# A change to a kernel

A Trainium2 kernel in Tile. Each change is traced through the code before it is run; then its result is given, and at the end why.

## The inputs

From the reference program:

~~~python
D_MODEL = 1024
BATCH = 1
SEQ = 1024
DEPTH = 1
N_META = 16
POOL_WIDTH = D_MODEL // 2
POOL_WINDOWS = (2, 4, 8, 16)
POOL_GROUP = POOL_WIDTH // len(POOL_WINDOWS)
N_HEADS = 8
HEAD_DIM = 64
ATTN_WIDTH = N_HEADS * HEAD_DIM
Q_BLOCK = 128
RMS_EPS = 1e-6
IN_SIZES = (POOL_WIDTH, POOL_WIDTH, ATTN_WIDTH, ATTN_WIDTH, ATTN_WIDTH, ATTN_WIDTH, N_HEADS, D_MODEL, D_MODEL)
N_IN = 2 * POOL_WIDTH + 4 * ATTN_WIDTH + N_HEADS + 2 * D_MODEL
kernel_name = "gated_pool_forgetting_attn_hybrid"
_drawn_inputs = setup_inputs
def setup_inputs(seed: int = 0) -> dict:
    key = jax.random.key(seed)
    ks = jax.random.split(key, 12)
    f0 = sum(IN_SIZES[:6])
    x = jax.random.normal(ks[0], (BATCH, SEQ, D_MODEL), jnp.float32)
    meta_tokens = jax.random.normal(ks[1], (N_META, D_MODEL), jnp.float32)
    norm_g = 1.0 + 0.02 * jax.random.normal(ks[2], (DEPTH, D_MODEL), jnp.float32)
    w_in = jax.random.normal(ks[3], (DEPTH, D_MODEL, N_IN), jnp.float32) * D_MODEL ** -0.5
    w_in = w_in.at[:, :, f0:f0 + N_HEADS].multiply(0.1)
    b_forget = (jnp.linspace(1.0, 6.0, N_HEADS, dtype=jnp.float32)[None, :]
                + 0.1 * jax.random.normal(ks[4], (DEPTH, N_HEADS), jnp.float32))
    pool_w = jax.random.normal(ks[5], (DEPTH, len(POOL_WINDOWS), POOL_GROUP, POOL_GROUP), jnp.float32) * POOL_GROUP ** -0.5
    pool_scale = 1.0 + 0.1 * jax.random.normal(ks[6], (DEPTH, POOL_WIDTH), jnp.float32)
    w_up_pool = jax.random.normal(ks[7], (DEPTH, POOL_WIDTH, D_MODEL), jnp.float32) * POOL_WIDTH ** -0.5
    w_up_attn = jax.random.normal(ks[8], (DEPTH, ATTN_WIDTH, D_MODEL), jnp.float32) * ATTN_WIDTH ** -0.5
    w_out = jax.random.normal(ks[9], (DEPTH, D_MODEL, D_MODEL), jnp.float32) * D_MODEL ** -0.5
    final_norm_g = 1.0 + 0.02 * jax.random.normal(ks[10], (D_MODEL,), jnp.float32)
    return {"x": x, "meta_tokens": meta_tokens, "norm_g": norm_g, "w_in": w_in,
            "b_forget": b_forget, "pool_w": pool_w, "pool_scale": pool_scale,
            "w_up_pool": w_up_pool, "w_up_attn": w_up_attn, "w_out": w_out,
            "final_norm_g": final_norm_g}
def setup_inputs(seed=0):
    import zlib
    import numpy as np
    out = dict(_drawn_inputs(seed))
    spreads = {}
    factors = {'meta_tokens': 5.035, 'norm_g': 6.331, 'final_norm_g': 2.922}
    for name, (base, spread) in spreads.items():
        noise = np.random.default_rng([zlib.crc32(name.encode()), seed]).standard_normal(out[name].shape)
        drawn = base * np.exp(spread * noise) if base else spread * noise
        out[name] = __import__('jax').numpy.asarray(drawn.astype(out[name].dtype))
    for name, factor in factors.items():
        out[name] = (out[name] * factor).astype(out[name].dtype)
    return out
~~~

## The kernel

This version passes the check below. Parts that the changes do not touch are left out, as marked.

~~~python
from contextlib import ExitStack
import concourse.bass as bass
import concourse.tile as tile
from concourse import mybir
from concourse._compat import with_exitstack
from concourse.masks import make_identity
F32 = mybir.dt.float32
F32R = mybir.dt.float32r
AF = mybir.ActivationFunctionType
ALU = mybir.AluOpType
AX = mybir.AxisListType
D = 1024
NM = 16
SEQ = 1024
L = NM + SEQ
KO = D // 128
H = 8
EPS = 1e-6
NEG = -1e30
KB = 128
NB = 9
KS = tuple(min(KB * b, L - KB) for b in range(NB))
OWN = L - KB * (NB - 1)
COL_U, COL_Z, COL_Q, COL_K, COL_V, COL_ZA = 0, 512, 1024, 1536, 2048, 2560
COL_F, COL_GP, COL_GA = 3072, 3080, 4104
PIECES = ((0, 384), (384, 768), (768, 1040))
HROW = 1088
# ... lines 28 to 34 stand in the diff
FIRST = 2200.0
NPH = 3
LAG = 2
NRC = 2
WARM = (4, 0)
def r32(ap):
    return ap.bitcast(F32)
def mm_ns(n):
    return max(n * 0.4219, 107.0)
@with_exitstack
def tile_hybrid_block(ctx, tc, x, meta, norm_g, w_in, b_forget, pool_w, pool_scale,
                      w_up_pool, w_up_attn, w_out, final_g, out):
    nc = tc.nc
    x2 = x.rearrange("b s d -> (b s) d")
    o2 = out.rearrange("b s d -> (b s) d")
    w_in2 = w_in[0].rearrange("(k p) n -> p k n", p=128)
    wup_p = w_up_pool[0].rearrange("(k p) n -> p k n", p=128)
    wup_a = w_up_attn[0].rearrange("(k p) n -> p k n", p=128)
    wout = w_out[0].rearrange("(k p) n -> p k n", p=128)
    PS = bass.MemoryType.PSUM
    def fill_up(pool, name):
        if PADS[name]:
            pool.tile([128, PADS[name] // 4], F32, name=name, bufs=1)
    cst = ctx.enter_context(tc.tile_pool(name="cst", bufs=1))
    HX = ExitStack()
    hp = HX.enter_context(tc.tile_pool(name="hp", bufs=1, side="right"))
    fill_up(cst, "lead")
    wp = ctx.enter_context(tc.tile_pool(name="wp", bufs=2))
    gp = ctx.enter_context(tc.tile_pool(name="gp", bufs=13))
    stg = ctx.enter_context(tc.tile_pool(name="stg", bufs=2))
    sm = ctx.enter_context(tc.tile_pool(name="sm", bufs=2))
    fill_up(sm, "rest")
    A = ExitStack()
    ap_ = A.enter_context(tc.tile_pool(name="ap", bufs=1))
    at_ = A.enter_context(tc.tile_pool(name="at", bufs=1))
    dr = ctx.enter_context(tc.tile_pool(name="dr", bufs=1, space=bass.MemoryType.DRAM))
# ... lines 71 to 94 left out
    negc = at_.tile([KB, NB, H], F32, name="negc")
    psc = cst.tile([128, 4], F32, name="psc")
    bfb = at_.tile([128, H], F32, name="bfb")
    def after(ins, prev):
        tc.add_manual_dep(ins.ins, prev.ins.name,
                          mybir.DependencyInfo(mybir.DependencyClass.NoSync, mybir.DependencyReason.DATA),
                          reason="order")
    def behind(ins, prev):
        tc.add_manual_dep(ins.ins, prev.ins.name,
                          mybir.DependencyInfo(mybir.DependencyClass.Sync, mybir.DependencyReason.DATA),
                          reason="wait")
    def rstd_of(ss):
        n = ss.shape[0]
        r = sm.tile([128, 1], F32, name="rstd", bufs=4)
        nc.gpsimd.tensor_scalar(r[:n], ss, EPS, None, op0=ALU.add)
        nc.gpsimd.tensor_tensor(r[:n], r[:n], epsp[:n], op=ALU.pow)
        return r
    hx = [[hp.tile([128, 4, HROW], F32R, name=f"{n}{j}")[:, :, :L] for n in ("hh", "hl")] for j in range(2)]
    hh4, hl4 = [list(t) for t in zip(*hx)]
    hh = [hh4[k // 4][:, k % 4, :] for k in range(KO)]
    hl = [hl4[k // 4][:, k % 4, :] for k in range(KO)]
    def pool_tt(out, x, y, op):
        for c in range(0, out.shape[-1], 256):
            ins = nc.gpsimd.tensor_tensor(out[:, c:c + 256], x[:, c:c + 256], y[:, c:c + 256], op=op)
        return ins
    def tt(out, x, y, op, eng):
        if eng is nc.gpsimd:
            pool_tt(out, x, y, op)
        else:
# ... lines 124 to 132 stand in the diff
        return r32(d[c][:, :, 512 * r:512 * r + 512])
    def rows_of(t):
        return t.rearrange("(k p) c -> p k c", p=128)
    puts, held, negs = [], [], []
    def put(dst, src):
        for r in (0, 256):
            puts.append((dst[r:r + 256], src[r:r + 256]))
    def put_g(dst, src):
        put(dst[:, :512], src[0])
        puts.append((dst[:, 512:], src[1]))
    def h_block(blk, k):
        f = ap_.tile([128, 2, 512], F32, name="f", tag="s", bufs=6)
        hi, lo = [hblock(d, blk)[:, k:k + 2] for d in (hh4, hl4)]
        if blk in ("12", "21"):
            nc.vector.scalar_tensor_tensor(f, hi, -1.0, lo, op0=ALU.mult, op1=ALU.subtract)
        else:
            nc.vector.tensor_tensor(f, hi, lo, op=ALU.add)
        nc.sync.dma_start(rows_of(HS[{"12": "C", "21": "X"}.get(blk, blk)])[:, k:k + 2], f)
    def copies(n, prev=None):
        for _ in range(min(n, len(puts))):
            ins = nc.sync.dma_start(*puts.pop(0))
            if prev is not None:
                after(ins, prev)
    put_g(GS[5], GB["12"])
    put_g(GS[1], GB["11"])
    put_g(GS[3], GB["22"])
    put(TD[5], WB["12"])
    put(TD[1], WB["11"])
    put_g(GS[2], GB["11"])
    put(TD[3], WB["22"])
    put(HS["A"], HS["X"])
    put_g(GS[4], GB["21"])
# ... lines 165 to 168 left out
    def w_chunk(col, raw=None, prev=None):
        if raw is None:
            raw = wp.tile([128, KO, 128], F32, name="raw")
            copies(4, nc.sync.dma_start(raw, w_in2[:, :, col:col + 128]))
        hi = wp.tile([128, KO, 128], F32R, name="whi", tag="wh")
        lo = wp.tile([128, KO, 128], F32R, name="wlo", tag="wl")
        for k in range(0, KO, 4):
            ins = nc.scalar.activation(hi[:, k:k + 4], raw[:, k:k + 4], AF.Copy)
            if prev is not None:
                after(ins, prev)
        for k in range(0, KO, 2):
            ins = nc.gpsimd.tensor_tensor(lo[:, k:k + 2], raw[:, k:k + 2], r32(hi[:, k:k + 2]), op=ALU.subtract)
        los.append(ins)
        return hi, lo
    def g_mm3(ps, terms):
# ... lines 184 to 186 left out
        for i, (a, b) in enumerate(seq):
# ... lines 188 to 206 left out
    junk = gp.tile([128, D], F32, name="junk", tag="g")
    def norm_load(i):
        c0 = i * 128
# ... lines 210 to 213 left out
    def norm_stat(xt, n):
        ss = sm.tile([128, 1], F32, name="ss")
        nc.scalar.activation(junk[:n], xt[:n], AF.Square, scale=D ** -0.5, accum_out=ss[:n])
        return rstd_of(ss[:n])
    def norm_scale(xt, n, r):
        for j, (c0, c1) in enumerate(HALVES):
# ... lines 220 to 222 left out
        c0 = i0 * 128
# ... lines 224 to 250 left out
    def alloc_q(p, zero=True):
        for e in range(2):
            QA[p, e] = gp.tile([128, SEQ], F32R, name="qa", tag="g")
            QL[p, e] = gp.tile([128, SEQ], F32R, name="ql", tag="g")
        if zero:
            zero_q(p)
    def alloc_k(p):
        for e in range(2):
            KA[p, e] = gp.tile([128, L], F32R, name="ka", tag="g")
    def keys_of(t0, t1):
        r = [(0, min(t1, SEQ) - t0, t0 + NM)]
        if t1 > SEQ:
            r.append((SEQ - t0, t1 - t0, 0))
        return [(slice(a, b), slice(d, d + b - a)) for a, b, d in r]
    def q_piece(p, w, c0, c1):
        ps = yield from g_proj(w, c0, c1)
        def hi(e, r):
            return nc.scalar.activation(QA[p, e][r, c0:c1], ps[rows(e)[0]], AF.Copy, scale=0.125)
# ... lines 269 to 275 left out
        q_evicts.append(last)
# ... lines 277 to 297 left out
    def v_blocks(p, *blocks):
        pt = (fill_bank() if spare[0] else third(psS, "ps")).rearrange("p (n e d) -> p n e d", e=2, d=64)
        for n, b in enumerate(blocks):
# ... lines 301 to 312 left out
        for c0, c1 in HALVES:
# ... lines 314 to 317 left out
        for c0, c1 in PIECES:
            yield from k_piece(p, w, c0, c1)
    def f_v(p):
        w = w_chunk(COL_V + p * 128)
        VT[p] = gp.tile([128, L], F32, name="vt", tag="g")
        v_alloc(p)
        for c0, c1 in PIECES:
# ... lines 325 to 328 left out
    def piece():
        turn[1] += 1
        if turn[1] % 3:
            return stg.tile([128, 512], F32, name="st")
        return ap_.tile([128, 512], F32, name="st3", tag="neg", bufs=1)
    def f_raw(key, col):
        w = w_chunk(col)
        dt = dr.tile([128, SEQ], F32, name=f"sp_{key[0]}{key[1]}")
        spill[key] = dt
        for c0, c1 in HALVES:
            ps = yield from g_proj(w, c0, c1)
            st = piece()
            evacs.append(nc.scalar.activation(st, ps, AF.Copy))
            stores.append(nc.sync.dma_start(dt[:, c0:c1], st))
    def f_u(g):
        w = w_chunk(COL_U + g * 128, early.get("u"), q_evicts[-2] if "u" in early else None)
        early.pop("u", None)
        dt = dr.tile([128, L], F32, name=f"sp_u{g}")
        spill["u", g] = dt
        for c0, c1 in PIECES:
            ps = yield from g_proj(w, c0, c1)
            st = piece()[:, :c1 - c0]
            nc.scalar.activation(st, ps, AF.Copy)
            for c, d in keys_of(c0, c1):
                last = nc.sync.dma_start(dt[:, d], st[:, c])
            stores.append(last)
    class Fill:
        def __init__(self):
            self.must, self.free, self.debt, self.now, self.cur, self.last = [], [], 0.0, 0, None, None
        def add(self, name, g, gate=0, apart=False):
            self.must.append((name, g, gate, apart))
        def add_free(self, g):
            self.free.append(("free", g, 0, False))
# ... lines 362 to 395 left out
    grow = gp.tile([1, D], F32, name="grow", tag="g")
# ... lines 397 to 404 left out
    for j, (c0, c1) in enumerate(HALVES):
        nc.tensor.matmul(gb[j], r32(onesr)[:1], grow[:, c0:c1], start=True, stop=True)
    warm_up(WARM[1])
    def load_raw(col, pool=None, tag="raw", parts=1):
        raw = (pool or wp).tile([128, KO, 128], F32, name="raw", tag=tag)
        for k in range(0, KO, KO // parts):
            nc.sync.dma_start(raw[:, k:k + KO // parts], w_in2[:, k:k + KO // parts, col:col + 128])
        return raw
    def split_hi(raw, pool, tag):
        hi = pool.tile([128, KO, 128], F32R, name="whi", tag=tag)
        nc.scalar.activation(hi, raw, AF.Copy)
        return hi
    def split_lo(raw, hi, pool, tag):
        lo = pool.tile([128, KO, 128], F32R, name="wlo", tag=tag)
        nc.gpsimd.tensor_tensor(lo, raw, r32(hi), op=ALU.subtract)
# ... lines 420 to 425 left out
    rv = load_raw(COL_V, gp, "g")
# ... lines 427 to 432 left out
    wq = [wp.tile([128, KO, 128], F32R, name=n, tag=t) for n, t in (("whi", "wh"), ("wlo", "wl"))]
# ... lines 434 to 440 left out
    hk_ = split_hi(rk, wp, "wh")
    wk = split_lo(rk, hk_, wp, "wl")
# ... lines 443 to 447 left out
    for t0, t1 in ((0, 256), (256, 512), (512, 768), (768, L)):
        todo += [("q", t0, min(t1, SEQ)), ("k", t0, t1), ("v", t0, t1)]
    blocks = {6: [("11", 0)], 7: [("11", 2), ("12", 0)], 8: [("12", 2), ("22", 0)], 9: [("22", 2)],
              10: [("21", 0)], 11: [("21", 2)]}
    for n, (kind, t0, t1) in enumerate(todo):
# ... lines 453 to 461 left out
        i = {0: 2, 1: 3, 3: 4, 4: 5, 5: 8, 6: 6, 7: 7}.get(n)
        if i is not None:
            norm_t(i, xts[i], ntok(i))
        if n == 0:
            hv_ = split_hi(rv, gp, "g")
            wv = split_lo(rv, hv_, gp, "g")
            VT[0] = gp.tile([128, L], F32, name="vt", tag="g")
            v_alloc(0)
        for blk, k in blocks.get(n, ()):
            h_block(blk, k)
        i = {1: 4, 2: 5, 3: 8, 4: 6, 5: 7}.get(n)
# ... lines 473 to 476 left out
        if n == 4:
            pw = stg.tile([128, 4, 128], F32, name="pw", tag="st")
# ... lines 479 to 506 left out
    def gates():
        fT = gp.tile([16, L], F32, name="fT", tag="g")
        tri = gp.tile([KB, 2, KB], F32, name="tri", tag="g")
# ... lines 510 to 530 left out
        nc.vector.tensor_tensor(z, z, pv[:, :, 1, :], op=ALU.add)
        nc.vector.scalar_tensor_tensor(u, z, -1.0, z, op0=ALU.mult, op1=ALU.max)
        nc.scalar.activation(u, u, AF.Exp, scale=-1.0)
        nc.vector.tensor_scalar(d, u, 1.0, None, op0=ALU.add)
        nc.scalar.activation(lf, d, AF.Ln)
        nc.vector.tensor_scalar(d, d, -1.0, None, op0=ALU.add)
        nc.vector.tensor_scalar(one, d, 0.0, None, op0=ALU.is_equal)
        nc.vector.tensor_tensor(lf, lf, u, op=ALU.mult)
        nc.vector.tensor_tensor(d, d, one, op=ALU.add)
        nc.vector.reciprocal(d, d)
        nc.vector.tensor_tensor(lf, lf, d, op=ALU.mult)
        nc.vector.tensor_tensor(u, u, one, op=ALU.mult)
        nc.vector.tensor_tensor(lf, lf, u, op=ALU.add)
        nc.vector.tensor_scalar(z, z, 0.0, None, op0=ALU.min)
        nc.vector.tensor_tensor(lf, lf, z, op=ALU.subtract)
        nc.vector.tensor_scalar(lf[:, NB - 1, :], lf[:, NB - 1, :], own, None, op0=ALU.mult)
        F.pull(8 * LATENCY)
        pc = psT.tile([128, 512], F32, name="pt")
        lff = lf.rearrange("p b h -> p (b h)")
        nc.tensor.matmul(pc[:KB, :NB * H], tri[:, 0, :], lff, start=True, stop=True)
        nc.tensor.matmul(pc[:KB, 128:128 + NB * H], tri[:, 1, :], lff, start=True, stop=True)
        nc.vector.memset(car[:, 0, :], 0.0)
        for b in range(1, NB):
            nc.vector.tensor_tensor(car[:, b, :], car[:, b - 1, :], pc[:KB, 128 + (b - 1) * H:128 + b * H], op=ALU.add)
        nc.vector.tensor_tensor(negc, car, pc[:KB, :NB * H].rearrange("p (b h) -> p b h", h=H), op=ALU.add)
        F.pull(LATENCY)
    exps, dves = [], []
    sums = dr.tile([16, 128, 16], F32, name="sums")
    accd = dr.tile([128, 16, 512], F32, name="accd")
# ... lines 560 to 566 stand in the diff
        d, r = [t.rearrange("r c -> (r c)").rearrange("(p m) -> p m", m=2048) for t in (dst, src)]
        behind(nc.gpsimd.dma_start(d, r, accum_op=ALU.add, max_dma_last_dim=8192), trs[-1])
    trs = []
    def move(b):
        if b == 2 and held:
            nc.sync.dma_start(*held.pop(0))
        while b == 3 and negs:
            nc.sync.dma_start(*negs.pop(0))
    def add_y(p):
        d, r = spill["y", p][:64], spill["y", p][64:]
        behind(nc.gpsimd.dma_start(d, r, accum_op=ALU.add, max_dma_last_dim=8192), trs[-1])
    def put_b():
        negs.append((HS["B"], HS["A"]))
    SUMS = {
        0: [(add, GS[1], GS[5])],
        1: [(add, GS[3], GS[5])],
        2: [(add, TD[1], TD[5])],
        3: [(add, TD[3], TD[5])],
        4: [(add, HS["X"], HS["11"])],
        5: [(add_y, 0)],
        6: [(add, HS["A"], HS["22"])],
        7: [(add, GS[2], GS[3]), (put_b,)],
        8: [(add, HS["B"], HS["11"])],
        9: [(add_y, 1)],
        10: [(add, HS["C"], HS["B"])],
        11: [(add, GS[4], GS[2])],
        12: [(add, TD[2], TD[3])],
        13: [(add_y, 2)],
        14: [(add, TD[4], TD[2])],
    }
    def sums_of(i):
        for fn, *args in SUMS.get(i, []):
# ... lines 599 to 607 stand in the diff
            self.p, self.e, self.half = p, e, half
            self.q0 = 512 * half
            self.t0 = NM + self.q0
            self.nb = 5 if half == 0 else NB
            self.kb = [KB] * self.nb
            self.c0 = [max(0, b * KB - self.t0) for b in range(self.nb)]
            self.S, self.P = [], {}
        def a_steps(self):
            for b in range(self.nb):
                w = 512 - self.c0[b]
                yield w, 1.04 * w + 70, 2 * mm_ns(w), (lambda b=b: self.qk(b))
        def c_steps(self):
            for b in range(self.nb):
                w = 512 - self.c0[b]
                yield w, 1.75 * w + 130, 2 * mm_ns(w), (lambda b=b: self.soft(b))
        def qk(self, b):
            p, e, q0, t0, kb, c0 = self.p, self.e, self.q0, self.t0, self.kb[b], self.c0[b]
            h = 2 * p + e
            ka, qa, ql = KA[p, e], QA[p, e], QL[p, e]
            d1 = max(0, min(512, b * KB + KB - t0))
            own_keys = b == NB - 1
            if b == 0:
                self.m = psT.tile([KB, 512], F32, name="pt")
            m = self.m
            if b % 2 == 0:
                self.st = ap_.tile([KB, 2, 512], F32, name="S", tag="s", bufs=6)
            s = self.st[:, b % 2, :]
            self.S.append(s)
            ps = third(psS, "ps")
# ... lines 637 to 652 left out
        def maxes(self, extra=0.0, hook=None):
            F.pull(LM1 + extra)
# ... lines 655 to 669 left out
            F.pull(LM2)
        def soft(self, b):
# ... lines 672 to 677 left out
            exps.append(nc.scalar.activation(s[:kb, c0:], s[:kb, c0:], AF.Exp))
# ... lines 679 to 682 left out
            dves.append(nc.vector.tensor_tensor(pl[:kb, c0:], s[:kb, c0:], r32(ph[:kb, c0:]), op=ALU.subtract))
# ... lines 684 to 688 left out
            for c in (range(c0, 512, 256) if b else ()):
                c1 = min(c + 256, 512)
                accs.append(nc.gpsimd.tensor_tensor(acc[:kb, c:c1], (S0 if b == 1 else acc)[:kb, c:c1],
# ... lines 692 to 697 left out
            kb, c0 = self.kb[b], self.c0[b]
            v = V[self.p, self.e][:kb, v_at(b)].rearrange("p j d -> p (j d)")
            nc.tensor.matmul(self.po[:, c0:], v, self.P[b][i][:kb, c0:], start=(b == 0 and i == 0),
                             stop=(b == self.nb - 1 and i == 1))
        def finish(self):
            hr, lr = rows(self.e)
            po, acc = self.po, self.acc
            t = ap_.tile([128, 512], F32, name="t")
            if self.p == 3:
                nc.scalar.activation(t[hr], po[lr], AF.Copy)
                nc.vector.tensor_tensor(t[hr], po[hr], t[hr], op=ALU.add)
            else:
                nc.scalar.activation(t, po, AF.Copy)
            if self.p == 3:
                nc.sync.dma_start(spill["y", 3][hr, self.q0:self.q0 + 512], t[hr])
            else:
                c0 = SEQ * self.e + self.q0
                nc.sync.dma_start(spill["y", self.p][:, c0:c0 + 512], t)
            held.append((accd[:, 4 * self.p + 2 * self.e + self.half], acc))
    def merged(a, c):
        out_ = []
        for lst in (a, c):
            tot = sum(s[0] for s in lst) or 1
            acc = 0.0
            for s in lst:
                out_.append(((acc + 0.5 * s[0]) / tot, s))
                acc += s[0]
        for _, (w, dve, pe, f) in sorted(out_, key=lambda t: t[0]):
# ... lines 726 to 732 stand in the diff
        F.add_free(f_raw(key, cols[key[0]] + 128 * key[1]))
    def pair_fill(p):
        if p < 4:
            F.add(f"q{p}", f_q(p))
            F.add(f"k{p}", f_k(p), apart=True)
            F.add(f"v{p}", f_v(p), 4 * p - 2)
            F.add(f"v{p}", v_blocks(p, 6, 7, 8, 0), 4 * p - 2, apart=True)
    pair_fill(1)
    gates()
    def sums_at(i, tr):
        trs.append(tr)
        sums_of(i)
    units = [Unit(p, e, half) for p in range(4) for e in range(2) for half in range(2)]
    merged(list(units[0].a_steps()), [])
    units[0].maxes(FIRST)
    for i, u in enumerate(units):
        nxt = units[i + 1] if i + 1 < 16 else None
        F.now = i
        if nxt is not None and nxt.p != u.p:
            F.until(f"q{nxt.p}", f"k{nxt.p}")
        merged(list(nxt.a_steps()) if nxt else [], list(u.c_steps()))
        F.pull(LATENCY)
        u.av(u.nb - 2, 0)
        u.av(u.nb - 3, 1)
        F.pull(LATENCY)
        u.av(u.nb - 1, 0)
        u.av(u.nb - 2, 1)
        u.av(u.nb - 1, 1)
# ... lines 761 to 763 left out
        if i == 12:
            g_raw0 = [gp.tile([128, 2, 512], F32, name="graw", tag="g") for _ in range(2)]
            for k in range(2):
                after(nc.sync.dma_start(g_raw0[k], rows_of(GSRC[0][0])[:, 2 * k:2 * k + 2]), stores[-1])
            g_w0 = [[gp.tile([128, 2, 512], F32R, name="gw0", tag="g") for _ in range(2)] for _ in range(2)]
# ... lines 769 to 785 left out
    def btile(name, dt=F32, tag="b"):
        return bp.tile([128, SEQ], dt, name=name, tag=tag, bufs=8)
# ... lines 788 to 792 left out
    def pool_mm(g):
        yh = hq.tile([128, SEQ], F32R, name="yh", tag="w")
        yl = hq.tile([128, SEQ], F32R, name="yl", tag="w")
        plh, pll = chains[g][1:]
        for c0, c1 in HALVES:
# ... lines 798 to 807 left out
    def attn_in(p):
        y = gp.tile([128, SEQ], F32, name="y", tag="g")
        if p == 3:
            nc.sync.dma_start(y, spill["y", p])
        else:
            for e in range(2):
                nc.sync.dma_start(y[rows(e)[0]], spill["y", p][:64, SEQ * e:SEQ * e + SEQ])
        Y[p] = y
    RC = {}
    def rc_in(p):
        RC[p] = rc = gp.tile([128, SEQ], F32, name="rc", tag="g")
        for e in range(2):
            rw = recs.rearrange("(h c) r -> h (c r)", h=H)[4 * e + p:4 * e + p + 1]
            nc.sync.dma_start(rc[rows(e)[0]], rw.to_broadcast([64, SEQ]))
    def attn_norm(p):
        nc.vector.tensor_tensor(Y[p], Y[p], RC[p], op=ALU.mult)
    def attn_out(p):
        nc.vector.tensor_tensor(Y[p], Y[p], za[p], op=ALU.mult)
        yh = hq.tile([128, SEQ], F32R, name="yah", tag="h")
        yl = hq.tile([128, SEQ], F32R, name="yal", tag="h")
        nc.scalar.activation(yh, Y[p], AF.Copy)
        nc.vector.tensor_tensor(yl, Y[p], r32(yh), op=ALU.subtract)
        ya.append((yh, yl))
    def pool_chain(g):
        u = U[g]
# ... lines 833 to 835 left out
        bufs2 = [gp.tile([128, L], F32, name="s2", tag="g") for _ in range(2 if g else 1)]
# ... lines 837 to 849 left out
    def pool_split(g):
        u = chains[g][0]
        plh, pll = [gp.tile([128, SEQ], F32R, name=n, tag="g") for n in ("plh", "pll")]
        nc.scalar.activation(plh, u[:, NM:], AF.Copy)
        nc.vector.tensor_tensor(pll, u[:, NM:], r32(plh), op=ALU.subtract)
        chains[g] += [plh, pll]
# ... lines 856 to 859 left out
    def acc_in(k):
        nc.sync.dma_start(zp[k % 2].rearrange("p (u c) -> p u c", u=2), accd[:, 2 * k:2 * k + 2])
    def acc_sum(k):
        at = zp[2 + k % 2]
        sall = XE[1][:, 0, :256].rearrange("p (u j) -> p u j", j=16)
        nc.vector.transpose(at, zp[k % 2])
        nc.vector.tensor_reduce(sall[:, 2 * k:2 * k + 2].rearrange("p u j -> p (u j)"),
                                at.rearrange("p (j b) -> p j b", b=32), axis=AX.X, op=ALU.add)
        if k + 2 < 8:
            acc_in(k + 2)
        if k == 7:
            nc.sync.dma_start(sums.rearrange("u p j -> p u j"), sall)
    def sums_in():
        for p in range(4):
            nc.sync.dma_start(lall[32 * p:32 * p + 32],
                              sums[4 * p:4 * p + 4].rearrange("u (a r) j -> r u a j", r=32))
    def sums_out():
        nc.vector.tensor_reduce(rall.rearrange("p (u j) -> p u j", u=4), lall.rearrange("p u a j -> p u j a"),
                                axis=AX.X, op=ALU.add)
        nc.vector.reciprocal(rall, rall)
        nc.vector.transpose(fin[:, 320:], rall)
        nc.sync.dma_start(recs.rearrange("(b p) r -> p b r", p=128), rect)
    chains, ya, zp, za = {}, [], {}, {}
    raw_h, op_h, op_w, raw_w = {}, {}, {}, {}
    for n in range(2):
        op_h[n] = [[d[n][:, 2 * k:2 * k + 2, :512] for k in range(2)] for d in (hh4, hl4)]
    room, homes = ["raw", "raw"], {}
    def pairs_in():
# ... lines 888 to 894 stand in the diff
        for k in range(2):
# ... lines 896 to 902 stand in the diff
        if not splits[0]:
            after(ins, evacs[-1])
        if splits[0] % 3 == 2:
            nc.vector.tensor_tensor(op[:, 1], raw, r32(op[:, 0]), op=ALU.subtract)
        else:
            for k in (0, 2):
                nc.gpsimd.tensor_tensor(op[:, 1, k:k + 2], raw[:, k:k + 2], r32(op[:, 0, k:k + 2]), op=ALU.subtract)
        splits[0] += 1
    splits = [0]
    def h_split(n):
        op_h[n] = [[hq.tile([128, 2, 512], F32R, name="gh", tag="h") for _ in range(2)] for _ in range(2)]
        hi, lo = op_h[n]
        for k in range(2):
            nc.scalar.activation(hi[k], raw_h[n][k], AF.Copy, scale=-1.0 if n == 2 else 1.0)
        for k in range(2):
            if n == 2:
                nc.vector.scalar_tensor_tensor(lo[k], raw_h[n][k], -1.0, r32(hi[k]), op0=ALU.mult, op1=ALU.subtract)
            else:
                nc.vector.tensor_tensor(lo[k], raw_h[n][k], r32(hi[k]), op=ALU.subtract)
    def stat(n, i, p, k):
        if n == 0 and i < 4:
            return g_w0[p][k // 2][:, k % 2, i * 128:(i + 1) * 128]
        return op_w[n, i][:, p, k]
# ... lines 926 to 932 stand in the diff
        if i < 4 and n in (0, 2, 5, 6):
            ps = ga_[i]
        else:
            ps = gb_[banks[0] % 4]
            banks[0] += 1
        onto[e] = ps
        m, fresh = 0, i > 3 or n not in (2, 5, 6)
        for p, q in ((0, 0), (0, 1), (1, 0)):
            for k in range(4):
                nc.tensor.matmul(ps, stat(n, i, p, k), op_h[n][q][k // 2][:, k % 2],
                                 start=fresh and m == 0, stop=m == 11, skip_group_check=True)
                m += 1
    def keep(dst, ps):
        evacs.append(nc.scalar.activation(dst, ps, AF.Copy))
    def silu(z, ps, scale=1.0):
        evacs.append(nc.scalar.activation(z, ps, AF.Silu, scale=scale))
    def plus_(dst, ps, a=None):
        return nc.vector.tensor_tensor(dst, ps, dst if a is None else a, op=ALU.add)
    later, due, clock = [], [], [0]
    def defer(k, f):
        due.append((clock[0] + k, f))
    def run_due(x):
        clock[0] = x
        for d in [d for d in due if d[0] <= x]:
            due.remove(d)
            d[1]()
    def g_store(j, half, src):
        later.append((spill["ga", j][:, half], src))
    def g_flush():
        while later:
            nc.sync.dma_start(*later.pop(0))
    def stage():
        return stg.tile([128, 512], F32, name="st")
    def evict(e):
        n, i = e
        ps = onto[e]
        if i < 4:
            if n == 0:
                keep(za[i][:, T0_], ps)
            elif n == 1:
                plus_(za[i][:, T0_], ps)
            elif n == 2:
                keep(zp[i][:, T0_], ps)
            elif n == 3:
                keep(zp[i][:, T1_], ps)
            elif n == 4:
                plus_(zp[i][:, T0_], ps)
                pool_tt(zp[i][:, T0_], zp[i][:, T0_], zp[i][:, T1_], ALU.add)
                defer(3, lambda: silu(zp[i][:, T0_], zp[i][:, T0_], -1.0))
            elif n == 5:
                plus_(zp[i][:, T1_], ps)
                defer(1, lambda: silu(zp[i][:, T1_], zp[i][:, T1_], -1.0))
# ... lines 985 to 997 stand in the diff
            keep(r, ps)
        elif n == 4:
# ... lines 1000 to 1018 stand in the diff
    acc_in(1)
    h_in(2)
    u_in(2)
    run(pool_chain(3))
    M2 = ExitStack()
    M2.enter_context(tc.manual_schedule())
# ... lines 1025 to 1033 stand in the diff
    def open_hq():
        nonlocal hq
        HX.close()
        hq = ctx.enter_context(tc.tile_pool(name="hq", bufs=8, side="right", reuse_waits="tile"))
    def pad_hq():
        hq.tile([128, SEQ], F32, name="wpad", tag="w")
        hq.tile([128, SEQ], F32, name="pad", bufs=1)
    def more_room():
        room.extend(("w", "w"))
        pairs_in()
    def steps_of(g):
        return lambda: next(g, None)
    c2_, c1_ = pool_chain(2), pool_chain(1)
    hq = None
    before = {
        (1, 3): [open_hq, lambda: h_split(2), lambda: pad_hq()],
    }
    extra = {
        (0, 0): [steps_of(c2_), lambda: u_in(1)],
# ... lines 1053 to 1059 stand in the diff
        (1, 5): [lambda: acc_sum(6), lambda: attn_in(1), lambda: h_in(4)],
        (2, 0): [more_room, lambda: acc_sum(7), lambda: h_split(3), sums_in],
        (2, 1): [steps_of(c2_), lambda: attn_in(2)],
        (2, 2): [steps_of(c2_), steps_of(c1_)],
        (2, 3): [steps_of(c1_), lambda: h_in(5)],
        (2, 4): [steps_of(c1_), lambda: attn_in(3)],
        (3, 0): [steps_of(c0_)],
        (3, 1): [lambda: h_split(4), sums_out],
        (3, 2): [steps_of(c0_)],
        (3, 3): [lambda: pool_split(3), lambda: rc_in(0), lambda: rc_in(1)],
        (3, 4): [lambda: h_in(6)],
        (3, 5): [lambda: pool_split(2)],
        (4, 1): [lambda: h_split(5)],
        (4, 2): [lambda: rc_in(2)],
        (4, 3): [lambda: attn_norm(0)],
        (4, 4): [lambda: attn_norm(1)],
        (4, 5): [lambda: pool_split(1), lambda: rc_in(3)],
        (5, 3): [lambda: h_split(6)],
        (5, 2): [lambda: attn_norm(2)],
        (5, 0): [lambda: silu(za[0][:, T0_], za[0][:, T0_])],
        (5, 4): [lambda: attn_norm(3), lambda: silu(za[1][:, T0_], za[1][:, T0_]),
                 lambda: silu(za[2][:, T0_], za[2][:, T0_])],
        (5, 5): [lambda: pool_split(0)],
        (6, 4): [lambda: silu(za[3][:, T0_], za[3][:, T0_])],
    }
# ... lines 1085 to 1105 stand in the diff
    def up_weights(j, a):
        raw = wp.tile([128, 4, 128], F32, name="rawu", tag="raw")
        nc.sync.dma_start(raw, (wup_p, wup_a)[a][:, :, j * 128:(j + 1) * 128])
        wh = wp.tile([128, 4, 128], F32R, name="whu", tag="wh")
        wl = wp.tile([128, 4, 128], F32R, name="wlu", tag="wl")
        last = nc.scalar.activation(wh, raw, AF.Copy)
        if (j, a) == (0, 0):
            for k in (0, 2):
                nc.gpsimd.tensor_tensor(wl[:, k:k + 2], raw[:, k:k + 2], r32(wh[:, k:k + 2]), op=ALU.subtract)
        else:
            nc.vector.tensor_tensor(wl, raw, r32(wh), op=ALU.subtract)
        return wh, wl, last
    def gate_row(j, a):
        t = btile("rl")
        nc.sync.dma_start(t, spill[("gp", "ga")[a], j])
        return t
# ... lines 1122 to 1128 stand in the diff
        if a:
            G[j] = gp.tile([128, SEQ], F32, name="G", tag="g")
        for c0, c1 in HALVES:
            ps = bank()
            run(g_mm3(ps, [(wh[:, k, :], wl[:, k, :], y[k][0][:, c0:c1], y[k][1][:, c0:c1])
                           for k in ((0, 1, 2, 3) if a else (3, 2, 1, 0))]))
            muls.append(nc.vector.tensor_tensor(sg_[:, c0:c1], ps, sg_[:, c0:c1], op=ALU.mult))
            if a:
                nc.vector.tensor_tensor(G[j][:, c0:c1], sg_[:, c0:c1], gt[j][:, c0:c1], op=ALU.add)
        if not a:
            gt[j] = sg_
    ws, rows_ = {}, {}
    run_due(99)
# ... lines 1142 to 1148 stand in the diff
            rows_[n, 0] = gate_row(n, 0)
    g_flush()
    evict((6, 0))
    ws[1, 0] = up_weights(1, 0)
    M2.close()
    W = {}
    T_ = (slice(0, 512), slice(512, 1024))
    WSRC = [WB["11"], WB["21"], TD[2], TD[1], TD[3], WB["22"], TD[4]]
    def w_load(n, h):
        tag, bufs = ("xe", 2) if (2 * n + h) % 8 > 5 else ("y", 6)
        W[n, h] = bp.tile([128, 2, 512], F32, name="W", tag=tag, bufs=bufs)
        return nc.sync.dma_start(W[n, h], WSRC[n].rearrange("(k p) c -> p k c", p=128)[:, 2 * h:2 * h + 2])
    def wk(n, k):
        return W[n, k // 2][:, k % 2, :]
    def operand(tag):
        return [[hq.tile([128, 2, 512], F32R, name="op" + tag, tag=tag) for _ in range(2)] for _ in range(2)]
    def pick(op_, k, n):
        return op_[n][k // 2][:, k % 2, :]
    def split_op(op_, k, src, neg=False):
        h_ = pick(op_, k, 0)
        if neg:
            nc.scalar.activation(h_, src, AF.Copy, scale=-1.0)
            return nc.vector.scalar_tensor_tensor(pick(op_, k, 1), src, -1.0, r32(h_), op0=ALU.mult, op1=ALU.subtract)
        nc.scalar.activation(h_, src, AF.Copy)
        return nc.vector.tensor_tensor(pick(op_, k, 1), src, r32(h_), op=ALU.subtract)
    X3 = [gp.tile([128, 2, 512], F32, name="X3", tag="g") for _ in range(2)]
    def side(d, k, blk):
        r, c = {"11": (0, 0), "12": (0, 1), "21": (1, 0), "22": (1, 1)}[blk]
# ... lines 1177 to 1189 left out
    for n, s in enumerate(steps):
# ... lines 1191 to 1214 left out
    fgb = gp.tile([128, D], F32, name="fgb", tag="g")
# ... lines 1216 to 1224 left out
    def prod(ps, A_, B_, i, start, c0=0, c1=512):
# ... lines 1226 to 1238 left out
    def arrive(r, c0, ps):
# ... lines 1240 to 1246 left out
        sq = stg.tile([128, 512], F32, name="sq", tag="st")
        marks.append((add, nc.scalar.activation(sq[:, :ps.shape[-1]], part, AF.Square, scale=D ** -0.5,
# ... lines 1249 to 1254 left out
    def store(r, c):
        o, t = wp.tile([128, D], F32, name="o", tag=("wh", "wl")[r % 2]), tots[r]
# ... lines 1257 to 1262 left out
        after(nc.scalar.activation(o[:, b0:b1], xr[r][:, b0:b1], AF.Copy, scale=t), marks[-1][1])
# ... lines 1264 to 1281 left out
    for n in range(7):
# ... lines 1283 to 1285 left out
        for i in range(4):
            if n == 6 and i == 3:
                for h, (c0, c1) in enumerate(((0, 256), (256, 512))):
# ... lines 1289 to 1313 left out
_INS = ['x', 'meta_tokens', 'norm_g', 'w_in', 'b_forget', 'pool_w', 'pool_scale',
        'w_up_pool', 'w_up_attn', 'w_out', 'final_norm_g']
_OUTS = [((1, 1024, 1024), 'float32')]
def kernel(**inputs):
# ... lines 1318 to 1324 left out
    for name in _INS:
        a = _np.ascontiguousarray(inputs[name])
        arrays[f"in_{name}_dram"] = a
        args.append(nc.dram_tensor(f"in_{name}_dram", a.shape, _mybir.dt.from_np(a.dtype), kind="ExternalInput").ap())
    for i, (shape, dtype) in enumerate(_OUTS):
        dt = _mybir.dt.from_np(_np.dtype(dtype))
        args.append(nc.dram_tensor(f"out_{i}_dram", shape, dt, kind="ExternalOutput").ap())
# ... lines 1332 to 1336 left out
~~~

## The check

Each version is built for the chip and then run in the instruction-level simulator with its race detector on. The run must end, and the outputs must be finite and agree with the reference within bounds. A version can fail by a data race, a semaphore race, a deadlock, NaN or inf, wrong values, a read of memory that it has not written, or a refusal by the build. The simulator fills memory that was never written with NaN and refuses most reads of bytes that still belong to an earlier tile. Tile gives a tile its slot at its first write; tiles of one tag take their slots in the order in which the code first writes them, while other ready work may be reordered; a deadlock over slots is found when the kernel is built.

## Change 1, to the kernel above

~~~diff
--- before.py
+++ after.py
@@ -28,7 +28,7 @@
 PADS = {"lead": 32, "rest": 128}
 HALVES = ((0, 512), (512, 1024))
 PJ, PT = 2, 2
-PACE = 1.32
+PACE = 1.17
 LATENCY = 1800.0
 LAT2 = 1600.0
 LM1, LM2 = 1400.0, 3200.0
@@ -124,9 +124,9 @@
             eng.tensor_tensor(out, x, y, op=op)
     TD = {n: dr.tile([512, 512], F32, name=f"td{n}") for n in (1, 2, 3, 4, 5)}
     WB = {"11": w_out[0][:512, :512], "12": w_out[0][:512, 512:], "21": w_out[0][512:, :512], "22": w_out[0][512:, 512:]}
-    GS = {n: dr.tile([512, 768], F32, name=f"gs{n}") for n in (1, 2, 3, 4, 5)}
-    GB = {f"{r + 1}{c + 1}": (w_in[0][512 * r:512 * r + 512, z:z + 512], w_in[0][512 * r:512 * r + 512, g:g + 256])
-          for r in range(2) for c, (z, g) in enumerate(((COL_ZA, COL_GA + 512), (COL_Z, COL_GA + 768)))}
+    GS = {n: dr.tile([512, 896], F32, name=f"gs{n}") for n in (1, 2, 3, 4, 5)}
+    GB = {f"{r + 1}{c + 1}": (w_in[0][512 * r:512 * r + 512, z:z + 512], w_in[0][512 * r:512 * r + 512, g:g + 384])
+          for r in range(2) for c, (z, g) in enumerate(((COL_ZA, COL_GA + 256), (COL_Z, COL_GA + 640)))}
     HS = {n: dr.tile([512, 512], F32, name=f"hs{n}") for n in ("11", "22", "A", "B", "C", "X")}
     def hblock(d, blk):
         r, c = int(blk[0]) - 1, int(blk[1]) - 1
@@ -560,7 +560,7 @@
     recs = dr.tile([256, 32], F32, name="recs")
     for p in range(4):
         spill["y", p] = dr.tile([128, SEQ if p == 3 else 2 * SEQ], F32, name=f"sp_y{p}")
-    for j in range(4, 8):
+    for j in range(2, 8):
         spill["ga", j] = dr.tile([128, SEQ], F32, name=f"sp_ga{j}")
     accs = []
     def add(dst, src):
@@ -599,9 +599,10 @@
             fn(*args)
     GSRC = [GB["11"], GB["21"], GS[2], GS[1], GB["22"], GS[3], GS[4]]
     def gsrc(n, q):
+        c0, w = {"a": (0, 256), "b": (256, 256), "g": (512, 256), "e": (768, 128)}[q]
         if n in (2, 3, 5, 6):
-            return GSRC[n][:, {"a": 0, "b": 256, "g": 512}[q]:][:, :256]
-        return GSRC[n][1] if q == "g" else GSRC[n][0][:, 256 * (q == "b"):][:, :256]
+            return GSRC[n][:, c0:c0 + w]
+        return GSRC[n][1][:, c0 - 512:c0 - 512 + w] if q in "ge" else GSRC[n][0][:, c0:c0 + w]
     HSRC = [None, None, HS["B"], HS["A"], HS["C"], HS["X"], HS["22"]]
     class Unit:
         def __init__(self, p, e, half):
@@ -726,7 +727,7 @@
             f()
             F.pull(max(0.0, PACE * dve - pe))
     cols = {"gp": COL_GP, "ga": COL_GA, "za": COL_ZA, "zp": COL_Z}
-    raws = [(n, j) for n, c in (("gp", 8), ("ga", 4)) for j in range(c)]
+    raws = [(n, j) for n, c in (("gp", 8), ("ga", 2)) for j in range(c)]
     for g in (3, 2, 1, 0):
         F.add_free(f_u(g))
     for key in raws:
@@ -888,7 +889,7 @@
         while pairs and room:
             e = pairs.pop(0)
             homes[e] = tag = room.pop(0)
-            raw_w[e] = (wp if tag == "raw" else hq).tile([128, 4, 256], F32, name="graw", tag=tag)
+            raw_w[e] = (wp if tag == "raw" else hq).tile([128, 4, 128 if e[1] == "e" else 256], F32, name="graw", tag=tag)
             nc.sync.dma_start(raw_w[e], rows_of(gsrc(*e)))
     def h_in(n):
         raw_h[n] = [wp.tile([128, 2, 512], F32, name="hraw", tag=t) for t in ("wh", "wl")]
@@ -896,7 +897,7 @@
             nc.sync.dma_start(raw_h[n][k], rows_of(HSRC[n])[:, 2 * k:2 * k + 2])
     def w_split(e):
         n, i = e
-        raw = raw_w[n, "aabbgg"[i]][:, :, 128 * (i % 2):][:, :, :128]
+        raw = raw_w[n, "aabbgge"[i]][:, :, 128 * (i % 2):][:, :, :128]
         op = bp.tile([128, 2, 4, 128], F32R, name="gw", tag="y", bufs=6)
         op_w[e] = op
         ins = nc.scalar.activation(op[:, 0], raw, AF.Copy)
@@ -926,7 +927,7 @@
     ga_ = [pool.tile([128, 512], F32, name=n) for pool, n in ((pj, "pj"), (pj, "pj"), (pk, "pj"), (psT, "pt"))]
     gb_ = [pool.tile([128, 512], F32, name=n) for pool, n in ((p8, "pj"), (p8, "pj"), (p8, "pj"), (psT, "pt"))]
     T0_, T1_ = slice(0, 512), slice(512, 1024)
-    order = [(n, i) for n in range(7) for i in {5: (3, 2, 1, 0, 4, 5), 6: (4, 5, 3, 2, 1, 0)}.get(n, range(6))]
+    order = [(n, i) for n in range(7) for i in {5: (3, 2, 1, 0, 4, 5, 6), 6: (4, 5, 6, 3, 2, 1, 0)}.get(n, range(7))]
     onto, banks = {}, [0]
     def g_prod(e):
         n, i = e
@@ -985,13 +986,13 @@
             else:
                 silu(za[i][:, T1_], ps)
             return
-        x, r = [t[:, i - 4] for t in XE]
+        x, r = [t[:, i - 4] for t in XE] if i < 6 else [X6[0][:, T0_], X6[0][:, T1_]]
         if n == 0:
             keep(x, ps)
         elif n in (1, 6):
-            st = stage()
+            st = stage() if i < 6 else (r if n == 1 else x)
             plus_(st, ps, x)
-            g_store(i, T0_ if n == 1 else T1_, st)
+            g_store(i - 2, T0_ if n == 1 else T1_, st)
         elif n == 2:
             plus_(x, ps)
         elif n == 3:
@@ -1000,19 +1001,19 @@
             st = stage()
             plus_(st, ps, x)
             plus_(st, r)
-            g_store(i + 2, T0_, st)
+            g_store(i + 1, T0_, st)
         else:
             plus_(x, ps)
             pool_tt(r, r, x, ALU.add)
-            g_store(i + 2, T1_, r)
+            g_store(i + 1, T1_, r)
     for i in range(4):
         za[i], zp[i] = btile("za"), btile("zp")
     XE = [bp.tile([128, 2, 512], F32, name=n, tag="xe", bufs=2) for n in ("gx", "ge")]
-    U = {}
+    U, X6 = {}, []
     def u_in(g):
         U[g] = gp.tile([128, L], F32, name="u", tag="g")
         nc.sync.dma_start(U[g], spill["u", g])
-    pairs = [(0, "g")] + [(n, q) for n in range(1, 7) for q in {5: "bag", 6: "gba"}.get(n, "abg")]
+    pairs = [(n, q) for n in range(7) for q in {0: "ge", 5: "bage", 6: "geba"}.get(n, "abge")]
     pairs_in()
     u_in(3)
     acc_in(0)
@@ -1025,9 +1026,9 @@
     halves = {}
     def split_next(e):
         w_split(e)
-        q = e[0], "aabbgg"[e[1]]
+        q = e[0], "aabbgge"[e[1]]
         halves[q] = halves.get(q, 0) + 1
-        if halves[q] == 2:
+        if halves[q] == (1 if q[1] == "e" else 2):
             room.append(homes[q])
             pairs_in()
     c0_ = pool_chain(0)
@@ -1053,7 +1054,7 @@
         (0, 1): [steps_of(c2_), lambda: acc_sum(0), lambda: h_in(3)],
         (0, 2): [lambda: acc_sum(1), lambda: u_in(0)],
         (0, 3): [lambda: acc_sum(2)],
-        (0, 4): [lambda: acc_sum(3)],
+        (0, 4): [lambda: X6.append(gp.tile([128, SEQ], F32, name="gxe", tag="g")), lambda: acc_sum(3)],
         (0, 5): [lambda: acc_sum(4)],
         (1, 1): [lambda: attn_in(0)],
         (1, 4): [lambda: acc_sum(5)],
@@ -1085,21 +1086,20 @@
     AH = 4
     for e in order[4:AH]:
         split_next(e)
-    for x, e in enumerate(order[:38]):
+    for x, e in enumerate(order[:45]):
         if x == 0:
             g_prod(order[0])
             g_prod(order[1])
-        if 4 <= x + AH < 42:
+        if 4 <= x + AH < 49:
             split_next(order[x + AH])
-        if x + 2 < 38:
+        if x + 2 < 45:
             g_prod(order[x + 2])
         for f in before.get(e, ()):
             f()
         run_due(x)
+        g_flush()
         if x:
             evict(order[x - 1])
-        if x % 3 == 2:
-            g_flush()
         for f in extra.get(e, ()):
             f()
     G, gt, muls = {}, {}, []
@@ -1122,7 +1122,7 @@
     def up(j, a, ws, sg_, prev=None):
         y = (ypl, ya)[a]
         wh, wl = ws[:2]
-        ins = nc.scalar.activation(sg_, sg_, AF.Sigmoid, scale=-1.0 if a and j > 5 else 1.0)
+        ins = nc.scalar.activation(sg_, sg_, AF.Sigmoid, scale=-1.0 if a and j > 4 else 1.0)
         after(ins, evacs[-1])
         if prev is not None:
             after(ins, prev)
@@ -1142,7 +1142,7 @@
     for n, i in enumerate((3, 2, 1, 0)):
         pool_mm(i)
         g_prod((6, i))
-        evict((6, i + 1) if n else (6, 5))
+        evict((6, i + 1) if n else (6, 6))
         if n == 2:
             ws[0, 0] = up_weights(0, 0)
         if n < 2:
~~~

### Trace

**Step 1. The diff, in order.**
- `PACE` goes from 1.32 to 1.17: less fill is pulled per unit.
- `GS` tiles widen to [512, 896]. The second source in `GB` widens to 384 columns, at GA+256 and GA+640.
- DRAM tiles `spill["ga", j]` now cover j = 2..7.
- `gsrc` gains "e", 128 columns at 768.
- `raws` keeps ga 0 and 1 only.
- `graw` is [128, 4, 128] for "e", in tags `raw` and `w`. `w_split` maps i = 6 to "e".
- `order` has seven i per n (49 products).
- `evict` handles i = 6 through `X6`; the store rows become i-2 and i+1.
- `pairs` gains "e", and `split_next` frees an "e" home after one split.
- `extra[(0, 4)]` makes the `gxe` tile in tag `g`.
- The loop bounds become 45, 49 and 45, and `g_flush` runs on every trip.
- The sigmoid sign flips for j > 4. The tail evicts (6, 6).

**Step 2. Are the columns and signs consistent?** Column block 1 holds ga chunks 2, 3, 4, and i = 4..6 stored at i-2 gives 2, 3, 4. Block 2 starts at 640, chunk 5, and i+1 gives 5, 6, 7. It ends at 640+384 = 1024. The block with the negated sign is 5, 6, 7, which `j > 4` selects. `put_g` copies [512, 384] into `dst[:, 512:]`, also 384 wide. These agree.

**Step 3. Does `add` still divide?** 512·896 = 458752 = 224·2048, a whole number; before it was 192 rows. Both sides are DRAM, so no partition limit applies. The split holds.

**Step 4. Do the copies still precede the sums with less fill?** Each `w_chunk` issues up to 4 of `puts`. `SUMS[0]` needs the first 6 puts, `SUMS[3]` needs 18, and `SUMS[4]` changes `HS["X"]`, so it needs put 20 (5 chunks). A chunk holds about 24·1024·0.42 ns, or 10.4 us of PE work. The printed pulls in `gates()` and `maxes(FIRST)` total about 23 us, and each unit adds roughly 12 to 14 us, of which the new `PACE` removes about 1. By unit 4 more than 50 us has been pulled, hence at least 5 chunks. The body of `pull` is left out, so this is an estimate, though nothing printed breaks it.

**Step 5. Raw weight homes.** `room` starts with two "raw" homes, filled by (0, g) and (0, e). At x=0 (0,4) is split. At x=1 (0,5) completes g and loads (1, a). At x=2 (0,6) completes e with its single split and loads (1, b). At x=3 (1,0) finds (1, a). At x=6 (1, e) is loaded and at x=9 it is split. For n=5, "bage" matches i = 3,2,1,0,4,5,6; for n=6, "geba" matches 4,5,6,3,2,1,0. At x=44 order[48] = (6,0) is split, so every pair arrives before its split.

**Step 6. Is `X6` ready, and are its halves safe?** It is appended at x=4; evict((0,6)) writes it at x=7. At n=1 `st = r` is stored from T1 and flushed at x=15. `keep(r, ps)` for (3,6) comes at x=28, after that DMA has been traced, so Tile orders the overwrite behind the read. At n=6, x is summed in place and stored by the tail flush. The live count of tag `g` (13 slots) cannot be formed, since lines allocating `g` tiles are left out.

**Step 7. Stage tiles and tail.** `g_flush()` precedes each evict, so a `st` tile is sent before the second reuse of its tag. The main loop produces up to order[44] = (6,6). The tail produces 3, 2, 1, 0 and evicts 6, 3, 2, 1, then 0. All are covered once.

**Step 8. Operands of the products against the pool switch.** `op_h[0]` and `op_h[1]` are views: `d[n][:, 2 * k:2 * k + 2, :512]` of `hh4` and `hl4`, which live in pool `hp` under `HX`. `before[(1, 3)]` runs `open_hq`, which does `HX.close()` and opens `hq` on the right side, then `h_split(2)`. Does every n=1 product come earlier?
- Old code, six per n: (1,3) is x=9. `g_prod(order[11])` = (1,5), the last n=1 product, is traced first, then `before`.
- New code, seven per n: (1,3) is x=10. `g_prod(order[12])` = (1,5). Then `HX.close()` and `h_split(2)` run. At x=11 `g_prod(order[13])` = (1,6), which reads `op_h[1]`.

No hunk touches the `before` entry, and nothing rebinds `op_h[1]`. So twelve matmuls read `hh4[1]` and `hl4[1]` after their pool has been closed and `hq` opened over that space.

**Step 9. What do those late reads cause?** A tile's release depends on all its accessors, so the releases of `hh4[1]` and `hl4[1]` wait for the (1,6) matmuls. The first writes into `hq` come in `h_split(2)` at x=10: four ScalarE activations, then VectorE `scalar_tensor_tensor` into `lo`. `tc.manual_schedule()` encloses this region, which suggests program order is kept. `hq` takes (8+8+1)·4096 = 69632 bytes, exactly the 4·4·1088·4 = 69632 of `hp`, so there is no spare space to the side.

Could (1,6) still slip ahead? It uses `gb_`; the seven n=1 products rotate over four banks, so (1,6) takes the bank of (1,2). That bank is emptied by `evict((1,2))`, a VectorE `plus_` at x=10, placed after `before` and so behind the VectorE half of `h_split(2)`. ScalarE and VectorE queues are strict FIFO in the Trainium skill. If `h_split(2)` waits for the release, the release waits for (1,6), (1,6) waits for `evict((1,2))`, and that waits behind `h_split(2)`. This is a cycle.

**Step 10. Other `h` uses.** `h_split(3)` at (2,0) takes the other four slots. `h_split(4)` at (3,1) follows (2,6), produced at (2,4). `h_split(5)` at (4,1) follows (3,6), and `h_split(6)` at (5,3), x=35, precedes (6,4)'s product at x=40. Only the n=1 boundary is short by one product.

**Step 11. Weighing.** The certain fault is the (1,6) product traced after `HX.close()`. With releases built from all accessors and the order held, the forecast is a wait cycle over the reused space, found at build. If instead the release were taken at the close alone, the result would be a read of reused bytes or a refusal of the closed tile. Columns, pair homes and stores look right.

Verdict before the run: it deadlocks (chance of passing: 4 in 100).

### Result

The version deadlocked.

~~~text
DeadlockException: Deadlock detected!
Tile graw_5384 (needed by I-5385, InstDMACopy from kernel.py::893) is waiting for a slot of tag 'raw' of pool 'wp' (bufs=2); all of that tag's slots are held by graw_5313, graw_5335.
If the tiles on a line above must be live at the same time, raise bufs= for their tag or give some of them another tag.
  line 1332, in kernel: with _tile.TileContext(nc) as tc:
~~~

## Trying a fix

Steps 8 and 9 found this cycle: by recount graw_5384 is pair (2, "g"), and graw_5313 and graw_5335 are (2, "a") and (2, "b"), whose splits queue behind `h_split(2)`. The switch belongs at (1, 4). Step 6's open count also fails: `gxe` makes fourteen `g` tiles at (3, 5).

~~~diff
--- before.py
+++ after.py
@@ -987,5 +987,5 @@
                 silu(za[i][:, T1_], ps)
             return
-        x, r = [t[:, i - 4] for t in XE] if i < 6 else [X6[0][:, T0_], X6[0][:, T1_]]
+        x, r = [t[:, i - 4] for t in XE] if i < 6 else [X6[n > 1][:, T0_], X6[n > 1][:, T1_]]
         if n == 0:
             keep(x, ps)
@@ -995,5 +995,5 @@
             g_store(i - 2, T0_ if n == 1 else T1_, st)
         elif n == 2:
-            plus_(x, ps)
+            plus_(x, ps, x if i < 6 else X6[0][:, T0_])
         elif n == 3:
             keep(r, ps)
@@ -1039,5 +1039,5 @@
     def pad_hq():
         hq.tile([128, SEQ], F32, name="wpad", tag="w")
-        hq.tile([128, SEQ], F32, name="pad", bufs=1)
+        X6.append(hq.tile([128, SEQ], F32, name="pad", bufs=1))
     def more_room():
         room.extend(("w", "w"))
@@ -1048,5 +1048,5 @@
     hq = None
     before = {
-        (1, 3): [open_hq, lambda: h_split(2), lambda: pad_hq()],
+        (1, 4): [open_hq, lambda: h_split(2), lambda: pad_hq()],
     }
     extra = {
~~~

At (1, 4) the last product on `hh4[1]` precedes the close, and `h_split(2)` still precedes (2, 0). At (3, 5) three `u`, four `y`, two `plh`/`pll`, two `rc`, `gxe` and two new tiles would need 14 of 13 slots. The unused `pad` takes the sum over from (2, 6), so `gxe` frees earlier at no extra space. Left-out `g` tiles and the new fill pace remain risks. Chance of passing: 77 in 100.

The patched version passed the check.

The run confirms that the patched version passes, not run on a chip; the two repairs were not tried apart, so neither the need for the `pad` hunks nor the tile count is proven. The patch cures the fault for the check and gives up `pad` as idle space. One reading is too wide: "whose splits queue behind `h_split(2)`". The split of `(2, 0)` is traced before it. The message names no pair.

## Why change 1 failed

The deciding rule is Tile's: the first tiles written in reused space wait for the last use of the tiles that held it. It applies here because `hq` opens over `hp`, and the `(1, 6)` product still reads `op_h[1]`. The wait becomes a cycle because that product needs the bank that `evict((1, 2))` empties, and this eviction stands behind `h_split(2)` on VectorE. The placement of single tiles inside the two pools is not printed; that the first `h` slots wait for `op_h[1]` is read from the equal sizes, the stop and the pass. Before the change, six products per n put `(1, 5)`, then the last reader, ahead of the switch.

The second rule is the slot count of a tag: a tile's first write waits until one of the 13 `g` slots is free. By the printed lines the old code just fits at `(3, 5)`, and `gxe`, kept to the end, takes one slot more. The slot that the second new tile would need comes from a release behind it on VectorE, `attn_norm(0)` at `(4, 3)`. No run showed this second fault.

On a chip. The build stops while the instructions are being ordered, so no program exists and nothing reaches a chip.

The trace in hindsight. The forecast was right, and steps 8 and 9 decided it; recounting x=10 and x=11, the bank shared with `(1, 2)`, and both 69632-byte sums confirms them. One detail of step 9 is false: `h_split(2)` issues two ScalarE activations, one for each k, not four, followed by two VectorE `scalar_tensor_tensor` instructions; the cycle does not depend on that count. The trace did not foresee that the builder would name tag `raw`. Step 5 followed the homes in program order only; carried on to x=11, it gives `(2, "g")` waiting on `(2, "a")`. Step 9 rested partly on an assumed meaning of the manual schedule, and the deadlock supports it without naming `hq`. Step 6 said that the live count of tag `g` cannot be formed, yet the printed lines give at least 14 tiles at `(3, 5)`. The pass of the patched version bears out step 4's estimate that the lower `PACE` still leaves the copies ahead of the sums.

To carry over. When a change lengthens the inner count of a software-pipelined loop, recompute every hook keyed to an inner index, above all one that closes a pool: trace the last product reading the old pool before the first write into the new one, or make sure that nothing this product waits for stands behind that write. If Tile then names another tag, look for what blocks the readers of the tiles holding its slots. When the change also adds a long-lived tile, count its tag at each later point, even if left-out lines allow only a lower bound.
